# A change to a kernel

A Trainium2 kernel in raw Bass. Each change is traced through the code before it is run; then its result is given, and at the end why.

## The inputs

From the reference program:

~~~python
D_MODEL = 1024
BATCH = 1
SEQ = 256
DEPTH = 2
D_FF = 2816
N_EVEN = (DEPTH + 1) // 2
N_ODD = DEPTH // 2
N_ADA = 9
EPS = 1e-6
NEG_INF = -1e30
Q_BLOCK = 128
CONV_WIDTH = 512
CONV_GROUPS = 8
CONV_TAPS = 3
MLA_HEADS = 8
MLA_NOPE = 64
MLA_ROPE = 32
MLA_V = 64
Q_LORA = 256
KV_LORA = 128
ROPE_THETA = 10000.0
HY_IN = 3 * CONV_WIDTH + Q_LORA + KV_LORA + MLA_ROPE
HY_MIX = CONV_WIDTH + MLA_HEADS * MLA_V
NSA_HEADS = 16
NSA_KV_HEADS = 2
NSA_GROUP = NSA_HEADS // NSA_KV_HEADS
NSA_DK = 64
CMP_BLOCK = 32
CMP_STRIDE = 16
CMP_HID = 128
SLC_BLOCK = 64
N_SEL = 8
WINDOW = 512
FORCE_SCORE = 1e4
NSA_KV_W = 2 * NSA_KV_HEADS * NSA_DK
NSA_IN = NSA_HEADS * NSA_DK + 3 * NSA_KV_W + 3 * NSA_HEADS
N_MIXERS = 2
CONV_WIDTH_2 = 31
N_HEADS = 8
HEAD_DIM = 64
QK_WIDTH = N_HEADS * 2 * HEAD_DIM
V_WIDTH = N_HEADS * 2 * HEAD_DIM
RMS_EPS = 1e-6
SUBLN_EPS = 1e-5
LN_EPS = 1e-5
N_CONV_LAYERS = (DEPTH + 1) // 2
N_ATTN_LAYERS = DEPTH // 2
_drawn_inputs = setup_inputs
def setup_inputs(seed=0):
    out = dict(first_inputs(seed))
    for name, value in second_inputs(seed + 1).items():
        if name != "x":
            out[name + "_2"] = value
    return out
def setup_inputs(seed=0):
    import zlib
    import numpy as np
    out = dict(_drawn_inputs(seed))
    spreads = {}
    factors = {'norm_g': 3.615,
     'hy_q_norm': 8.0,
     'hy_kv_norm': 8.0,
     'nsa_cmp_pe': 21.264,
     'nsa_gate_b': 23.262,
     'attn_lambda_q1_2': 6.694,
     'attn_lambda_q2_2': 3.944,
     'conv_b_pw1_2': 2.667,
     'conv_ln_b_2': 2.809}
    for name, (base, spread) in spreads.items():
        noise = np.random.default_rng([zlib.crc32(name.encode()), seed]).standard_normal(out[name].shape)
        drawn = base * np.exp(spread * noise) if base else spread * noise
        out[name] = __import__('jax').numpy.asarray(drawn.astype(out[name].dtype))
    for name, factor in factors.items():
        out[name] = (out[name] * factor).astype(out[name].dtype)
    return out
~~~

## The kernel

This version passes the check below. Parts that the changes do not touch are left out, as marked.

~~~python
import math
from contextlib import ExitStack
from itertools import groupby
import numpy as np
import concourse.bass as bass
from concourse import mybir
F32 = mybir.dt.float32
F32R = mybir.dt.float32r
BF16 = mybir.dt.bfloat16
I32 = mybir.dt.int32
ALU = mybir.AluOpType
ACT = mybir.ActivationFunctionType
AXX = mybir.AxisListType.X
P = 128
T = 256
TT = T // P
D = 1024
KD = D // P
FF = 2816
STEP = 2 * P
NSTEP = FF // STEP
SLAB = 2048
EPS = 1e-6
DVE_TAPS = 20
NADA = 9
PAIR = 4
# ... lines 27 to 31 left out
def inv_freq():
    half = 16
    return (np.float32(10000.0) ** (-np.arange(half, dtype=np.float32) / np.float32(half))).astype(np.float32)
VEC = {}
def _columns():
    at = 0
# ... lines 38 to 66 left out
    def take(self, name, n=1):
        v = self.get(name, 0)
        self[name] = v + n
        return v
def program(nc, x_in, pos_in, vec_in, con_in, ada_in, stream_in, out):
    ctx = ExitStack()
    with ctx:
        def sb(name, shape, dt=F32):
            return ctx.enter_context(nc.sbuf_tensor(name, shape, dt))
        def ps(name, shape):
            return ctx.enter_context(nc.psum_tensor(name, shape, F32))
        def sem(name):
            return ctx.enter_context(nc.semaphore(name))
# ... lines 80 to 85 left out
        hf = sb("hf", [P, KD, T])
# ... lines 87 to 95 left out
        root = sb("root", [P, TT])
        var = sb("var", [P, 8])
        vec = sb("vec", [P, NVEC])
        cact = sb("cact", [P, 8])
        mod = sb("mod", [P, 2 * NADA * KD])
# ... lines 101 to 106 stand in the diff
        ident_b = sb("ident_b", [P, P], BF16)
        causal_b = sb("causal_b", [P, P], BF16)
        dist_b = sb("dist_b", [P, TT, T], BF16)
        cmp_b = sb("cmp_b", [P, TT, NCMP], BF16)
# ... lines 111 to 116 left out
        vt = sb("vt", [P, TT, D])
        ot = sb("ot", [P, TT, D])
# ... lines 119 to 121 left out
        sums = sb("sums", [P, 3, 8])
        rec = sb("rec", [P, 8])
        gates = sb("gates", [P, TT, 48])
        Y = ps("Y", [P, KD, T])
        AB = ps("AB", [P, 2, 512])
        M = ps("M", [P, 512])
# ... lines 128 to 143 left out
        sq_ready = sem("sq_ready")
        pair_ready = sem("pair_ready")
        y_ready = sem("y_ready")
        stat_ready = sem("stat_ready")
        root_ready = sem("root_ready")
        rstd_ready = sem("rstd_ready")
# ... lines 150 to 157 left out
        dve_link = sem("dve_link")
# ... lines 159 to 173 left out
        p_ready = sem("p_ready")
        t_ready = sem("t_ready")
# ... lines 176 to 182 stand in the diff
        ot_ready = sem("ot_ready")
        turned = sem("turned")
# ... lines 185 to 201 left out
        def v(name, i=0, n=1, rows=slice(None)):
            at = VEC[name][0] + i
            return vec[rows, at:at + n]
        def modv(layer, j, k=0, n=1):
            at = (layer * NADA + j) * KD + k
# ... lines 207 to 213 left out
        for n in range(6):
            layer, j = divmod(n, 3)
            plan.append(("norm", n))
# ... lines 217 to 219 left out
        for n in range(6):
            layer, j = divmod(n, 3)
            plan.append(("norm", 6 + n))
# ... lines 223 to 225 left out
        NSLAB = sum({"ffn": 3 * NSTEP, "hybrid": 14, "nsa": 16, "conformer": 12, "diff": 16}.get(kind, 0)
                    for kind, *_ in plan)
        SQ_DONE, n_sq = {}, 0
        for kind, *a in plan:
            if kind in ("norm", "final", "conformer") or kind == "add" and a[0] >= 6:
# ... lines 231 to 238 stand in the diff
        def score_bank(g, lead):
            b = g % (lead + 1)
            return Y[:, 2 * b:2 * b + 2, :].rearrange("p k t -> p (k t)") if b < 2 else AB[:, 0, :]
        def turn_bank(G):
            return Y[:, 4 + 2 * (G % 2):6 + 2 * (G % 2), :].rearrange("p k t -> p (k t)")
        def out_bank(bt):
            return M if bt % 2 == 0 else N
# ... lines 246 to 249 left out
        blocks = [hf[:, 2 * kv:2 * kv + 2, :].rearrange("p k t -> p (k t)")[:, 0:32 * NCMP] for kv in range(2)]
# ... lines 251 to 255 left out
        def mla_groups():
            gs = []
            for t in range(TT):
# ... lines 259 to 267 left out
        def nsa_groups():
            gs, bt = [], 0
            for t in range(TT):
                for g in range(2):
                    for branch in range(3):
# ... lines 273 to 283 left out
                        else:
                            nk = (t + 1) * P
                            for h in range(0, 8, 2):
# ... lines 287 to 292 left out
                                at = (branch - 1) * P + g * 64
# ... lines 294 to 318 left out
        def result_bank(eng, c, n, b):
            last = c["slab"] - c["ahead"] - 1
            if n % 3 == 1:
                j = last - 3 + b
                eng.wait_ge(used[j % 3], j // 3 + 1)
            elif b < 3:
                eng.wait_ge(y_ready, 3 * (n // 3 * 2 + n % 3 // 2) + b + 1)
            else:
                eng.wait_ge(used[last % 3], last // 3 + 1)
        @block.sync
        def _(sp):
# ... lines 330 to 343 left out
            def begin():
# ... lines 345 to 348 left out
                sp.dma_start(hf[:, :, :].rearrange("p k t -> p (k t)")[:, 0:NCON], con_in).then_inc(con_loaded, 16)
# ... lines 350 to 398 left out
        def _(pe):
# ... lines 400 to 410 left out
            def begin():
                pe.wait_ge(const_ready, 1)
                cols(0)
                stat_tree(hf)
                for q in range(1, 4):
                    cols(q)
            def sums(parts, ones_):
                for i, (done, n, sq) in enumerate(parts):
                    pe.wait_ge(done, n)
                    for t in range(TT):
                        mm = nc.tensor.matmul(M[:, t:t + 1], sq[:, t * P:(t + 1) * P], ones_[:, 0:1],
                                              start=(i == 0 and t == 0), stop=(i == len(parts) - 1),
                                              skip_group_check=True)
                mm.then_inc(stat_ready, 1)
            def spread():
                pe.wait_ge(root_ready, TT * c.take("stat") + TT)
                for t in range(TT):
                    mm = nc.tensor.matmul(N[:, t * P:(t + 1) * P], root[:, t:t + 1].to_broadcast([P, P]),
                                          ident[:, :], start=True, stop=True)
                mm.then_inc(rstd_ready, 1)
            def stat(n_chunks, ones_, base=0):
                s0 = c.take("sq", n_chunks)
# ... lines 433 to 441 stand in the diff
                    c.take("sq", KD)
                elif n >= 6:
                    stat(KD, ones[1024])
                elif n:
                    stat_tree(hf)
# ... lines 447 to 449 left out
            def up(ab, slot, between=None):
                for cc in range(2):
                    if cc and between:
                        between()
                    for k in range(KD):
                        at = k * 2 * P + cc * P
                        mm = mm3(AB[:, ab, cc * T:(cc + 1) * T], hi[slot][:, at:at + P], lo[slot][:, at:at + P],
                                 h_hi[:, k, :], h_lo[:, k, :], k == 0, k == KD - 1)
                mm.then_inc(used[slot], 1)
            def by_chunk(banks):
                js = [c.take("slab") for _ in banks]
                for k in range(KD):
                    wait_h(k)
                    for j, bank in zip(js, banks):
# ... lines 464 to 466 left out
                        for cc in range(2):
                            at = k * 2 * P + cc * P
# ... lines 469 to 473 left out
            def down(slot, t_hi=g_hi, t_lo=g_lo, first=False, last=False):
                for n in range(KD):
                    for cc in range(2):
                        at = cc * D + n * P
# ... lines 478 to 483 left out
            def ffn(f):
                q0, n_ada = ADA_FFN.get(f, (0, 0))
                g0 = c.take("g", NSTEP)
# ... lines 487 to 495 left out
                pe.wait_ge(glo_done, g0 + 1)
                down(ring[2][0], first=True)
                def steps(lo_i, hi_i, ada):
                    with pe.Fori(lo_i, hi_i) as i:
# ... lines 500 to 502 left out
                        pe.wait_ge(gf_done, i + g0)
# ... lines 504 to 507 left out
                        pe.wait_ge(glo_done, i + g0)
# ... lines 509 to 516 left out
                pe.wait_ge(glo_done, g0 + NSTEP)
# ... lines 518 to 538 left out
            def features(outs, paced=False):
                w_hi, w_lo, done = slab()
                for cc in range(2):
                    for k in range(KD):
                        if paced and cc == 0:
                            wait_h(k)
                        at = k * 2 * P + cc * P
# ... lines 546 to 560 left out
            def turn(n_chunks):
                for m in range(n_chunks // 2):
                    bank = result((h_ready, c["h"] + KD - n_chunks + 2 * m + 2))
                    for cc in range(2):
                        for t in range(TT):
                            at = (2 * m + cc) * P
# ... lines 567 to 569 left out
            def attention(groups, lead, beside=None):
                g0 = c.take("grp", len(groups))
# ... lines 572 to 583 left out
                def transposes(g):
# ... lines 585 to 589 left out
                    for u in range(len(gr["units"])):
                        for t in range(gr["tiles"]):
                            at = u * gr["room"] + t * P
# ... lines 593 to 620 left out
            def hybrid():
# ... lines 622 to 633 left out
                for h in range(0, 8, 2):
                    outs = halves(result("a", "d"))
                    for cc in range(2):
                        for r in range(2):
                            at = r * D + (h + cc) * P
# ... lines 639 to 642 left out
                for h in range(0, 8, 2):
                    outs = halves(result("a"))
                    for cc in range(2):
                        at = (h + cc) * P
# ... lines 647 to 649 left out
                for t in range(TT):
                    bank = result("d")
                    vh, vl = (s_[:, 0:8 * P].rearrange("p (h n) -> p h n", h=8)[:, :, 64:128] for s_ in (w_hi, w_lo))
# ... lines 653 to 718 left out
            def diff():
# ... lines 720 to 726 left out
                nc.tensor.matmul(bank[:, 0:2], ones[128][:, :], small[:, 4:6], start=True, stop=True
# ... lines 728 to 731 left out
                pe.wait_ge(ot_ready, TT)
                turn(8)
                out_product()
            steps = {"begin": begin, "norm": norm, "ffn": ffn, "add": add, "final": final, "hybrid": hybrid, "nsa": nsa,
                     "conformer": conformer, "diff": diff}
            for kind, *a in plan:
                if kind in steps:
                    steps[kind](*a)
        @block.gpsimd
# ... lines 741 to 755 stand in the diff
                        pool.wait_ge(dw_part, k - 1)
                    n = TAPS - taps_dve[k]
# ... lines 758 to 761 left out
            for kind, *a in plan:
                if kind == "conformer":
                    diagonals()
                if kind == "norm" and a[0] >= 6:
                    c.take("sq", KD)
                elif kind in ("norm", "final", "conformer"):
                    tree(hf)
                elif kind == "add" and a[0] >= 6:
                    tree(ysq)
                elif kind == "hybrid":
                    c.take("sq", 3)
        @block.scalar
        def _(act):
            c = Count()
            def link(ins):
                act_n = c.take("link") + 1
                ins.then_inc(act_link, 1)
                act.wait_ge(act_link, act_n)
            def split(slot, n):
                if not isinstance(n, int) or n:
                    act.wait_ge(used[slot], n)
                act.wait_ge(raw_in[slot], n * 16 + 16)
                nc.scalar.activation(hi[slot][:, :], raw[slot][:, :], ACT.Copy).then_inc(hi_done[slot], 1)
            def next_slab():
                if c.get("ahead", 0):
                    c["ahead"] -= 1
                else:
                    j = c.take("slab")
                    split(j % 3, j // 3)
# ... lines 791 to 795 left out
            def begin():
                act.wait_ge(vec_loaded, 16)
                nc.scalar.activation(cact[:, :], v("c", 0, 8), ACT.Silu).then_inc(act_ready, 1)
# ... lines 799 to 805 stand in the diff
                        act.wait_ge(x_new, c["x_new"] - KD + k + 1)
                    nc.scalar.activation(hf[:, k, :], x[:, k, :], ACT.Square).then_inc(sq_ready, 1)
            def rope_tables():
                act.wait_ge(rope_in, 1)
                nc.scalar.activation(sin_, qT[:, 1, :], ACT.Sin, scale=small[:, 3:4])
                nc.scalar.activation(cos_, qT[:, 3, :], ACT.Sin).then_inc(rope_ready, 1)
            def norm(n):
                c.take("hh", KD)
                if n in DEFERRED:
                    g = pre_gain(n)
                    for k in range(KD):
                        act.wait_ge(x_new, c["x_new"] - KD + k + 1)
                        nc.scalar.activation(h_hi[:, k, :], x[:, k, :], ACT.Copy, scale=g[:, k:k + 1]
                                             ).then_inc(hh_ready, 1)
                        nc.scalar.activation(hf[:, k, :], x[:, k, :], ACT.Square).then_inc(sq_ready, 1)
                    return
# ... lines 822 to 827 stand in the diff
                        nc.scalar.activation(h_hi[:, k, :], hf[:, k, :], ACT.Identity,
                                             bias=modv(n // 3, 3 * (n % 3), k)).then_inc(hh_ready, 1)
                    else:
                        nc.scalar.activation(h_hi[:, k, :], hf[:, k, :], ACT.Copy).then_inc(hh_ready, 1)
            def g_split(g, to=g_hi):
                act.wait_ge(gf_done, g + 1)
                nc.scalar.activation(to[:, :], gf[:, :], ACT.Copy).then_inc(ghi_done, 1)
            def ffn(f):
                g0 = c.take("g", NSTEP)
# ... lines 837 to 842 left out
                (sa, na), (sb_, nb), (sw, nw) = step_slots(j0)
# ... lines 844 to 850 left out
                def step(i, a_bank, slot_b, n_b, first=False, a=True):
                    if first:
                        split(sb_, i + nb)
                    silu_of(i + (g0 - 1), a_bank, slot_b, n_b)
                    if not first:
                        split(sb_, i + nb)
                    split(sw, i + nw)
                    g_split(i + (g0 - 1))
                    if a:
                        split(sa, i + (na + 1))
# ... lines 861 to 863 left out
                step(NSTEP - 1, AB[:, A, :], sb_, NSTEP - 1 + nb, a=False)
                j = c["slab"] - 2
# ... lines 866 to 871 stand in the diff
                if n >= 6:
                    for b in range(KD // 2):
                        result_bank(act, c, n, b)
# ... lines 875 to 893 stand in the diff
            def ready(j):
                j += c["base"]
# ... lines 896 to 907 left out
            def attention(groups, lead, beside=None):
                g0 = c.take("grp", len(groups))
                b0 = c.take("batch", groups[-1]["batch"] + 1)
                for s_, gr in enumerate(groups):
                    G, bt = g0 + s_, b0 + gr["batch"]
# ... lines 913 to 917 left out
                    for u in range(len(gr["units"])):
                        at = u * gr["room"]
                        ins = nc.scalar.activation(
                            pr[:, G % 3, at:at + gr["nk"]], score_bank(s_, lead)[:, at:at + gr["nk"]], ACT.Exp,
                            bias=nmax[:, G % 4, u:u + 1], accum_out=sums[:, bt % 3, gr["sums"] + u:gr["sums"] + u + 1])
# ... lines 923 to 925 left out
            def turn(n_chunks, gain_=None, first=0):
                for m in range(n_chunks // 2):
                    bk = bank()
                    act.wait_ge(turned, c.take("turned") + 1)
                    for cc in range(2):
                        k = first + 2 * m + cc
                        scale = 1.0 if gain_ is None else gain_
                        nc.scalar.activation(h_hi[:, k, :], halves(bk)[cc], ACT.Copy, scale=scale
                                             ).then_inc(hh_ready, 1)
            def hybrid():
# ... lines 936 to 939 left out
                for n, (to, k1) in enumerate(((0, 2), (2, 1))):
# ... lines 941 to 944 left out
                    for k in range(k1):
                        nc.scalar.activation(hf[:, to + k, :], vt[:, n, k * T:(k + 1) * T], ACT.Square
                                             ).then_inc(sq_ready, 1)
# ... lines 948 to 955 left out
                nc.scalar.activation(z_hi[:, 0:T], hf[:, 3, :], ACT.Copy).then_inc(lat_hi, 1)
                def copy_u(n, j):
# ... lines 958 to 960 left out
                    nc.scalar.activation(silu[:, (n % 2) * T:(n % 2 + 1) * T], bank()[:, 0:T], ACT.Copy
# ... lines 962 to 965 left out
                for h in range(0, 8, 2):
                    passing() if h < 6 else ready(5)
                    read(nc.scalar.activation(qT[0:64, h:h + 2, :].rearrange("p h t -> p (h t)"), bank()[0:64, :],
                                         ACT.Copy))
                next_slab()
                for h in range(0, 8, 2):
                    passing()
                    read(nc.scalar.activation(kT[0:64, h:h + 2, :].rearrange("p h t -> p (h t)"), bank()[0:64, :],
                                         ACT.Copy))
# ... lines 975 to 980 left out
                act.wait_ge(yc_done, 2)
                ready(9)
# ... lines 983 to 988 stand in the diff
                start_mixer()
                for _ in range(3):
                    next_slab()
                for j in range(4):
                    ready(j)
                    read(nc.scalar.activation(qT[:, 2 * j:2 * j + 2, :].rearrange("p k t -> p (k t)"), bank(), ACT.Copy,
                                         scale=0.125))
                    next_slab()
                for kv in range(2):
# ... lines 998 to 1001 left out
                    nc.scalar.activation(t3[0:64, :, :], b3[0:64, :, :], ACT.Copy)
                    nc.scalar.activation(t3[64:128, :, 0:T - 1], b3[64:128, :, 1:T], ACT.Copy
# ... lines 1004 to 1006 left out
                for n in range(2):
# ... lines 1008 to 1012 left out
                    read(nc.scalar.activation(k3[64:128, :, 1, :], b3[64:128, :, :], ACT.Copy))
# ... lines 1014 to 1017 left out
                for kv in range(2):
                    act.wait_ge(blk_ready, kv + 1)
                    nc.scalar.activation((g_hi, z_hi)[kv][:, 0:32 * NCMP], blocks[kv], ACT.Copy).then_inc(cmp_hi, 1)
# ... lines 1021 to 1027 left out
                nc.scalar.activation(kcz[0:64, 0, :], bk[0:64, 0:2 * NCMP], ACT.Copy)
                read(nc.scalar.activation(kcz[64:128, 1, :], bk[64:128, 0:2 * NCMP], ACT.Copy))
                passing()
                read(nc.scalar.activation(vcz[0:NCMP, :], bank()[0:NCMP, 0:128], ACT.Copy))
                for _ in range(3):
                    next_slab()
# ... lines 1034 to 1039 stand in the diff
                start_mixer()
                for _ in range(3):
                    next_slab()
                for j in range(8):
# ... lines 1044 to 1046 left out
                    nc.scalar.activation(silu[:, (j % 2) * T:(j % 2 + 1) * T], bank()[:, T:2 * T], ACT.Sigmoid,
                                         bias=v("b_pw1", 8 + j)).then_inc(u_copied, 1)
                    next_slab()
                for k in range(KD):
                    act.wait_ge(cen_ready, k + 1)
                    nc.scalar.activation(hf[:, k, :], qT[:, k, :], ACT.Square).then_inc(sq_ready, 1)
                operand()
                for k in range(KD + 1):
                    if k < KD:
                        act.wait_ge(ln_u, k + 1)
                        nc.scalar.activation(kT[:, k, :], hf[:, k, :], ACT.Silu, bias=v("ln_b", k)).then_inc(ln_silu, 1)
# ... lines 1058 to 1063 stand in the diff
                start_mixer()
                for _ in range(3):
                    next_slab()
                for j in range(4):
                    ready(j)
                    read(nc.scalar.activation(qT[:, 2 * j:2 * j + 2, :].rearrange("p k t -> p (k t)"), bank(), ACT.Copy,
                                         scale=0.125))
                    next_slab()
                act.wait_ge(kt_zeroed, 2)
                for j in range(4, 8):
# ... lines 1074 to 1076 left out
                    nc.scalar.activation(kz[0:64, h:h + 2, 0, :], b3[0:64, :, :], ACT.Copy)
                    read(nc.scalar.activation(kz[64:128, h:h + 2, 1, :], b3[64:128, :, :], ACT.Copy))
                    next_slab()
                for j in range(8, 12):
                    ready(j)
                    at = (j - 8) * 2 * P
                    read(nc.scalar.activation(vt[:, :, at:at + 2 * P], bank().rearrange("p (a b) -> p a b", a=TT), ACT.Copy))
                    next_slab()
                passing()
                nc.scalar.activation(small[:, 6:8], bank()[:, 0:2], ACT.Exp, scale=float(P)).then_inc(lam_exp, 1)
# ... lines 1087 to 1092 stand in the diff
                     "conformer": conformer, "diff": diff}
            for kind, *a in plan:
                if kind in steps:
                    steps[kind](*a)
        @block.vector
        def _(dve):
            c = Count()
            def link(ins):
                n = c.take("link") + 1
                ins.then_inc(dve_link, 1)
                dve.wait_ge(dve_link, n)
            def split(slot, n):
                dve.wait_ge(hi_done[slot], n + 1)
                nc.vector.tensor_tensor(lo[slot][:, :], raw[slot][:, :], hi[slot][:, :].bitcast(F32),
                                        ALU.subtract).then_inc(lo_done[slot], 1)
            def next_slab():
                if c.get("ahead", 0):
                    c["ahead"] -= 1
                else:
                    j = c.take("slab")
                    split(j % 3, j // 3)
# ... lines 1114 to 1131 left out
            def mod_out(q):
                dve.wait_ge(ada_cols, q + 1)
                at = q * PAIR
                b = vec[:, bass.ds(at + VEC["ada_b"][0], PAIR)]
# ... lines 1136 to 1141 stand in the diff
                nc.vector.memset(small[:, :], 0.0)
                nc.vector.memset(zero_b[:, :], 0.0).then_inc(const_ready, 1)
# ... lines 1144 to 1147 left out
                con = hf[:, :, :].rearrange("p k t -> p (k t)")
# ... lines 1149 to 1151 left out
                nc.vector.tensor_copy(dist_b[:, :, :].rearrange("p a b -> p (a b)"),
                                      con[:, CON["dist"]:CON["dist"] + TT * T])
                nc.vector.tensor_copy(cmp_b[:, :, :].rearrange("p a b -> p (a b)"),
                                      con[:, CON["cmp"]:CON["cmp"] + TT * NCMP])
# ... lines 1156 to 1160 left out
                rstd_of(EPS, copy=False)
# ... lines 1162 to 1197 left out
            def root_of(eps, scale=None):
                dve.wait_ge(stat_ready, c.take("stat") + 1)
                vh, tmp = var[:, 0:TT], var[:, TT:2 * TT]
                link(nc.vector.tensor_scalar(vh, M[:, 0:TT], eps, -0.5, ALU.add, ALU.mult))
                link(nc.vector.tensor_scalar(root[:, :].bitcast(I32), vh.bitcast(I32), -0.5, RSQRT_SEED,
                                             ALU.mult, ALU.add))
                for step in range(3):
                    for t in range(TT):
                        y = root[:, t:t + 1]
                        nc.vector.scalar_tensor_tensor(tmp[:, t:t + 1], y, y, vh[:, t:t + 1], ALU.mult, ALU.mult
                                                       ).then_inc(dve_link, 1)
                    at = c.take("link", TT)
                    last = step == 2 and scale is None
                    for t in range(TT):
                        y = root[:, t:t + 1]
                        dve.wait_ge(dve_link, at + t + 1)
                        nc.vector.scalar_tensor_tensor(y, tmp[:, t:t + 1], 1.5, y, ALU.add, ALU.mult
                                                       ).then_inc(root_ready if last else dve_link, 1)
                    if not last:
                        dve.wait_ge(dve_link, c.take("link", TT) + TT)
                if scale is not None:
# ... lines 1219 to 1224 stand in the diff
                if copy:
                    link(nc.vector.tensor_copy(rstd[:, :], N[:, 0:T]))
            def low_half(n, k):
                dve.wait_ge(hh_ready, c["hh"] + k + 1)
# ... lines 1229 to 1235 stand in the diff
                if n in DEFERRED:
                    c.take("hh", KD)
# ... lines 1238 to 1244 left out
                                                        v("norm_g", n * KD, KD), ALU.add, ALU.mult))
                    g = gain[:, :]
# ... lines 1247 to 1253 stand in the diff
                for k in range(KD + 1):
                    if k < KD:
                        nc.vector.scalar_tensor_tensor(hf[:, k, :], x[:, k, :], g[:, k:k + 1], N[:, 0:T],
                                                       ALU.mult, ALU.mult).then_inc(u_ready, 1)
                    if k:
                        j = k - 1
                        dve.wait_ge(hh_ready, hh0 + k)
                        if n < 6:
                            ins = nc.vector.scalar_tensor_tensor(
                                h_lo[:, j, :], hf[:, j, :], modv(n // 3, 3 * (n % 3), j),
                                h_hi[:, j, :].bitcast(F32), ALU.add, ALU.subtract)
                        else:
                            ins = nc.vector.tensor_tensor(h_lo[:, j, :], hf[:, j, :], h_hi[:, j, :].bitcast(F32),
# ... lines 1267 to 1284 left out
            def gate_lo(g, to_hi=g_hi, to_lo=g_lo):
                dve.wait_ge(ghi_done, g + 1)
                nc.vector.tensor_tensor(to_lo[:, :], gf[:, :], to_hi[:, :].bitcast(F32), ALU.subtract
                                        ).then_inc(glo_done, 1)
            def ffn(f):
                q0, n_ada = ADA_FFN.get(f, (0, 0))
                a0 = c.take("ada0", n_ada)
                g0 = c.take("g", NSTEP)
# ... lines 1293 to 1295 left out
                if f >= 4:
                    root_of(EPS)
                j0 = c.take("slab", 3 * NSTEP - 4) - 1
                (sa, na), (sb_, nb), (sw, nw) = step_slots(j0)
                if f == 0:
                    rope_angles()
                def step(i, a_bank, b_bank, slot_b, n_b, out_, mac_, a, first=False):
                    if first:
                        split(sb_, i + nb)
                    if first and f >= 4:
                        dve.wait_ge(rstd_ready, c["stat"])
                        link(nc.vector.tensor_copy(rstd[:, :], N[:, 0:T]))
                    if f >= 4:
                        gate_scaled(i + (g0 - 1), a_bank, b_bank, slot_b, n_b)
                    else:
# ... lines 1311 to 1324 stand in the diff
                    with dve.Fori(run[0], run[-1] + 1) as i:
                        step(i, AB[:, A, :], AB[:, B, :], sb_, i + nb, *flags)
                j = c["slab"] - 2
                if f >= 4:
                    gate_scaled(g0 + NSTEP - 1, AB[:, A, :], AB[:, B, :], j % 3, j // 3 + 1)
                else:
                    gate_mul(g0 + NSTEP - 1, AB[:, B, :])
                next_slab()
                gate_lo(g0 + NSTEP - 1, z_hi, z_lo)
# ... lines 1334 to 1338 left out
            def add(n):
                c.take("x_new", KD)
                half = 0.5 if n % 3 != 1 else 1.0
                if n < 6:
                    dve.wait_ge(ada_mod, c["mod"])
                    g_src = modv(n // 3, 3 * (n % 3) + 2, 0, KD)
                else:
                    l, j = divmod(n - 6, 3)
# ... lines 1347 to 1356 stand in the diff
                    for k in range(KD):
                        if k % 2 == 0:
                            result_bank(dve, c, n, k // 2)
# ... lines 1360 to 1367 stand in the diff
                        nc.vector.tensor_tensor(hf[:, k, :], hf[:, k, :], N[:, 0:T], ALU.mult).then_inc(dve_link, 1)
                        c.take("link")
                    if 1 <= k <= KD:
                        dve.wait_ge(dve_link, c["link"] - (1 if k < KD else 0))
                        nc.vector.tensor_tensor(x[:, k - 1, :], x[:, k - 1, :], hf[:, k - 1, :], ALU.add
                                                ).then_inc(x_new, 1)
                    if n + 1 in DEFERRED and k >= 2:
# ... lines 1375 to 1381 stand in the diff
                                                       ALU.mult, ALU.mult).then_inc(x_new, 1)
                    if k >= 1:
# ... lines 1384 to 1395 left out
            def reciprocals(bt, n):
                link(nc.vector.tensor_scalar(rec[:, 0:n], sums[:, bt % 3, 0:n], 1e-20, None, ALU.max))
                link(nc.vector.reciprocal(rec[:, 0:n], rec[:, 0:n]))
            def attention(groups, lead, batch, beside=None):
                n = len(groups)
                g0 = c.take("grp", n)
                b0 = c.take("batch", groups[-1]["batch"] + 1)
                for s_ in range(n + lead + 2):
# ... lines 1404 to 1419 left out
                    if s_ >= lead + 2:
                        g = s_ - lead - 2
                        if g == n - 1 or groups[g + 1]["batch"] != groups[g]["batch"]:
                            dve.wait_ge(pv_done, g0 + g + 1)
# ... lines 1424 to 1527 left out
            def nsa():
# ... lines 1529 to 1535 left out
                for kv in range(2):
# ... lines 1537 to 1540 left out
                    for half in range(2):
                        at = kv * 32 + half * 16
# ... lines 1543 to 1596 left out
            def conformer():
# ... lines 1598 to 1602 left out
                def taps(j):
                    n = taps_dve[j]
                    for tap in range(n):
                        for k in (j, j + 1):
                            src = upad[:, k, tap:tap + T]
                            at = c.take("link")
# ... lines 1609 to 1611 left out
                            else:
                                dve.wait_ge(dve_link, at - 1)
                                ins = nc.vector.scalar_tensor_tensor(qT[:, k, :], src, v("w_dw", tap * KD + k),
                                                                     qT[:, k, :], ALU.mult, ALU.add)
                            ins.then_inc(dve_link, 1)
                    dve.wait_ge(dve_link, c["link"])
                    for k in (j, j + 1):
                        dve.wait_ge(dw_part, 2 * (k // 2) + 2)
                        nc.vector.tensor_tensor(qT[:, k, :], qT[:, k, :], Y[:, k, :], ALU.add).then_inc(dw_done, 1)
# ... lines 1621 to 1646 left out
            def diff():
# ... lines 1648 to 1659 left out
                def head_norms(t):
                    sq = hf[:, 4 * t:4 * t + 4, :].rearrange("p k t -> p (k t)")
# ... lines 1662 to 1718 left out
        for half in range(2):
# ... lines 1720 to 1750 left out
        for half in range(2):
# ... lines 1752 to 1803 left out
~~~

## The check

Each version is built for the chip and then run in the instruction-level simulator with its race detector on. The run must end, and the outputs must be finite and agree with the reference within bounds. A version can fail by a data race, a semaphore race, a deadlock, NaN or inf, wrong values, a read of memory that it has not written, or a refusal by the build. The simulator fills memory that was never written with NaN and refuses most reads of bytes that still belong to an earlier tile.

## Change 1, to the kernel above

~~~diff
--- before.py
+++ after.py
@@ -101,6 +101,7 @@
         gain = sb("gain", [P, KD])
         gate = sb("gate", [P, KD])
         gate_bias = sb("gate_bias", [P, KD])
+        eps_ = sb("eps", [P, 2])
         ident = sb("ident", [P, P])
         ones = {n: sb(f"ones{n}", [P, P]) for n in (1024, 256, 128)}
         one = sb("one", [P, 2])
@@ -176,7 +177,7 @@
         pt_ready = sem("pt_ready")
         pv_done = sem("pv_done")
         o_read = sem("o_read")
-        gate_done = sem("gate_done")
+        sqrt_ready = sem("sqrt_ready")
         yg_ready = sem("yg_ready")
         acc_ready = sem("acc_ready")
         up_scaled = sem("up_scaled")
@@ -231,8 +232,8 @@
                 n_sq += KD
             elif kind == "hybrid":
                 n_sq += 3
-            if kind == "norm":
-                SQ_DONE[a[0]] = n_sq
+            if kind == "norm" or kind == "add" and a[0] >= 6:
+                SQ_DONE[kind, a[0]] = n_sq
         ADA_FFN = {0: (4, 10), 1: (16, 10), 2: (26, 8), 3: (34, 2)}
         ADA_MIX = (14, 15)
         LEAD = {"mla": 1, "nsa": 2, "diff": 2}
@@ -433,9 +434,10 @@
                 sums([(sq_ready, s0 + k + 1, hf[:, base + k, :]) for k in range(n_chunks)], ones_)
                 spread()
             def stat_tree(sq):
-                s0, p0 = c.take("sq", KD), c.take("pair", 4)
-                sums([(pair_ready, p0 + 3, sq[:, 0, :]), (pair_ready, p0 + 4, sq[:, 4, :]),
-                      (sq_ready, s0 + 7, sq[:, 6, :]), (sq_ready, s0 + 8, sq[:, 7, :])], ones[1024])
+                s0, p0 = c.take("sq", KD), c.take("pair", 3)
+                sums([(sq_ready, s0 + 5, sq[:, 4, :]), (sq_ready, s0 + 6, sq[:, 5, :]),
+                      (pair_ready, p0 + 3, sq[:, 0, :]), (sq_ready, s0 + 7, sq[:, 6, :]),
+                      (sq_ready, s0 + 8, sq[:, 7, :])], ones[1024])
                 spread()
             def norm(n):
                 if n in DEFERRED:
@@ -741,15 +743,13 @@
         def _(pool):
             c = Count()
             def tree(sq):
-                s0, p0 = c.take("sq", KD), c.take("pair", 4)
+                s0, p0 = c.take("sq", KD), c.take("pair", 3)
                 pool.wait_ge(sq_ready, s0 + 2)
                 nc.gpsimd.tensor_tensor(sq[:, 0, :], sq[:, 0, :], sq[:, 1, :], ALU.add).then_inc(pair_ready, 1)
                 pool.wait_ge(sq_ready, s0 + 4)
                 nc.gpsimd.tensor_tensor(sq[:, 2, :], sq[:, 2, :], sq[:, 3, :], ALU.add).then_inc(pair_ready, 1)
                 pool.wait_ge(pair_ready, p0 + 2)
                 nc.gpsimd.tensor_tensor(sq[:, 0, :], sq[:, 0, :], sq[:, 2, :], ALU.add).then_inc(pair_ready, 1)
-                pool.wait_ge(sq_ready, s0 + 6)
-                nc.gpsimd.tensor_tensor(sq[:, 4, :], sq[:, 4, :], sq[:, 5, :], ALU.add).then_inc(pair_ready, 1)
             def diagonals():
                 for k in range(KD):
                     if k >= 2:
@@ -799,7 +799,13 @@
                 act.wait_ge(x_loaded, 16)
                 act.wait_ge(const_ready, 2)
                 squares()
+                c.take("stat")
                 ahead(1)
+            def deviation():
+                act.wait_ge(stat_ready, c.take("stat") + 1)
+                nc.scalar.activation(root[:, :], M[:, 0:TT], ACT.Sqrt, bias=eps_[:, 0:1]).then_inc(sqrt_ready, 1)
+            def sqrt_table():
+                nc.scalar.activation(eps_[:, 1:2], eps_[:, 0:1], ACT.Sqrt)
             def squares():
                 for k in range(KD):
                     if c.get("x_new"):
@@ -822,6 +828,7 @@
                 u0 = c.take("u", KD)
                 if n:
                     squares()
+                    deviation()
                 for k in range(KD):
                     act.wait_ge(u_ready, u0 + k + 1)
                     if n < 6:
@@ -866,6 +873,9 @@
                 silu_of(g0 + NSTEP - 1, AB[:, A, :], j % 3, j // 3 + 1)
                 next_slab()
                 g_split(g0 + NSTEP - 1, z_hi)
+                if f >= 4:
+                    c.take("stat")
+                sqrt_table()
                 ahead()
             def add(n):
                 c.take("x_new", KD)
@@ -875,19 +885,12 @@
                         for k in (2 * b, 2 * b + 1):
                             bias = v("b_pw2", k) if n == 7 else 0.0
                             nc.scalar.activation(ysq[:, k, :], Y[:, k, :], ACT.Square, bias=bias).then_inc(sq_ready, 1)
-                        if b == 0:
-                            act.wait_ge(gate_done, n - 5)
-                        for k in (2 * b, 2 * b + 1):
-                            if n == 7:
-                                nc.scalar.activation(hf[:, k, :], Y[:, k, :], ACT.Identity, scale=gate[:, k:k + 1],
-                                                     bias=gate_bias[:, k:k + 1]).then_inc(yg_ready, 1)
-                            else:
-                                nc.scalar.activation(hf[:, k, :], Y[:, k, :], ACT.Copy, scale=gate[:, k:k + 1]
-                                                     ).then_inc(yg_ready, 1)
+                    deviation()
             def final():
                 for k in range(KD):
                     act.wait_ge(x_new, c["x_new"] - KD + k + 1)
                     nc.scalar.activation(hf[:, k, :], x[:, k, :], ACT.Square).then_inc(sq_ready, 1)
+                deviation()
                 c.take("x_new", KD)
             def start_mixer():
                 c["base"] = c["slab"] - c["ahead"]
@@ -983,6 +986,8 @@
                 for k in range(4):
                     nc.scalar.activation(h_hi[:, k, :], hf[:, 4 + k, :], ACT.Copy).then_inc(hh_ready, 1)
                 turn(4, first=4)
+                c.take("stat", 2)
+                sqrt_table()
                 next_slab()
                 ahead()
             def nsa():
@@ -1034,6 +1039,7 @@
                 attention(nsa_groups(), LEAD["nsa"])
                 operand()
                 turn(8)
+                sqrt_table()
                 next_slab()
                 ahead()
             def conformer():
@@ -1058,6 +1064,8 @@
                     if k:
                         act.wait_ge(ln_silu, k)
                         nc.scalar.activation(h_hi[:, k - 1, :], kT[:, k - 1, :], ACT.Copy).then_inc(hh_ready, 1)
+                c.take("stat")
+                sqrt_table()
                 next_slab()
                 ahead()
             def diff():
@@ -1087,6 +1095,7 @@
                 attention(diff_groups(), LEAD["diff"])
                 operand()
                 turn(8, gain_=gain[:, 0:1])
+                sqrt_table()
                 next_slab()
                 ahead()
             steps = {"begin": begin, "norm": norm, "ffn": ffn, "add": add, "final": final, "hybrid": hybrid, "nsa": nsa,
@@ -1136,6 +1145,7 @@
                 nc.vector.tensor_tensor(mod[:, bass.ds(at, PAIR)], M[:, 0:PAIR], b, ALU.add).then_inc(ada_mod, 1)
             def begin():
                 nc.vector.memset(one[:, :], 1.0)
+                nc.vector.memset(eps_[:, :], EPS)
                 for n, t in ones.items():
                     nc.vector.memset(t[:, :], 1.0 / n)
                 nc.vector.memset(pr[:, :, :], 0.0)
@@ -1219,6 +1229,24 @@
                     for t in range(TT):
                         nc.vector.tensor_scalar(root[:, t:t + 1], root[:, t:t + 1], scale, None, ALU.mult
                                                 ).then_inc(root_ready, 1)
+            def root_of_sqrt():
+                c.take("stat")
+                vh, tmp = var[:, 0:TT], var[:, TT:2 * TT]
+                dve.wait_ge(sqrt_ready, c.take("sqrt") + 1)
+                nc.vector.tensor_scalar(vh, M[:, 0:TT], EPS, -0.5, ALU.add, ALU.mult).then_inc(dve_link, 1)
+                c.take("link")
+                link(nc.vector.reciprocal(root[:, :], root[:, :]))
+                for t in range(TT):
+                    y = root[:, t:t + 1]
+                    nc.vector.scalar_tensor_tensor(tmp[:, t:t + 1], y, y, vh[:, t:t + 1], ALU.mult, ALU.mult
+                                                   ).then_inc(dve_link, 1)
+                at = c.take("link", TT)
+                for t in range(TT):
+                    y = root[:, t:t + 1]
+                    dve.wait_ge(dve_link, at + t + 1)
+                    nc.vector.scalar_tensor_tensor(y, tmp[:, t:t + 1], 1.5, y, ALU.add, ALU.mult
+                                                   ).then_inc(root_ready, 1)
+                dve.wait_ge(rstd_ready, c["stat"])
             def rstd_of(eps, scale=None, copy=True):
                 root_of(eps, scale)
                 dve.wait_ge(rstd_ready, c["stat"])
@@ -1229,7 +1257,7 @@
                 nc.vector.scalar_tensor_tensor(h_lo[:, k, :], x[:, k, :], pre_gain(n)[:, k:k + 1],
                                                h_hi[:, k, :].bitcast(F32), ALU.mult, ALU.subtract).then_inc(h_ready, 1)
             def square_sum(n):
-                dve.wait_ge(sq_ready, SQ_DONE[n])
+                dve.wait_ge(sq_ready, SQ_DONE["norm", n])
                 nc.vector.tensor_reduce(rstd[:, :], hf[:, :, :].rearrange("p k t -> p t k"), AXX, ALU.add
                                         ).then_inc(acc_ready, 1)
             def norm(n):
@@ -1247,7 +1275,7 @@
                 else:
                     g = pre_gain(n)
                 if n:
-                    rstd_of(EPS, copy=False)
+                    root_of_sqrt()
                 u0 = c.take("u", KD)
                 hh0 = c.take("hh", KD)
                 c.take("h", KD)
@@ -1311,14 +1339,14 @@
                         gate_mul(i + (g0 - 1), b_bank)
                     if not first:
                         split(sb_, i + nb)
+                    split(sw, i + nw)
+                    gate_lo(i + (g0 - 1))
                     if out_:
                         mod_out(i + (q0 - 2))
+                    if a:
+                        split(sa, i + (na + 1))
                     if mac_:
                         mac(0, i + (q0 - 1), i + (a0 - 1))
-                    split(sw, i + nw)
-                    gate_lo(i + (g0 - 1))
-                    if a:
-                        split(sa, i + (na + 1))
                 step(1, y_bank(0), y_bank(1), (j0 - 1) % 3, (j0 - 1) // 3 + 1, False, n_ada > 0, True, first=True)
                 for flags, run in groupby(range(2, NSTEP), lambda i: (i <= n_ada + 1, i <= n_ada, i < NSTEP - 1)):
                     run = list(run)
@@ -1347,10 +1375,7 @@
                     g_src = v("mix_post", l * KD, KD) if j == 1 else v("ffn_post", (2 * l + j // 2) * KD, KD)
                 if n == 7:
                     link(nc.vector.tensor_scalar(gate[:, :], g_src, half, None, ALU.mult))
-                    nc.vector.tensor_tensor(gate_bias[:, :], gate[:, :], v("b_pw2", 0, KD), ALU.mult
-                                            ).then_inc(gate_done, 1)
-                elif n >= 6:
-                    nc.vector.tensor_scalar(gate[:, :], g_src, half, None, ALU.mult).then_inc(gate_done, 1)
+                    link(nc.vector.tensor_tensor(gate_bias[:, :], gate[:, :], v("b_pw2", 0, KD), ALU.mult))
                 else:
                     link(nc.vector.tensor_scalar(gate[:, :], g_src, half, None, ALU.mult))
                 if n < 6:
@@ -1360,8 +1385,14 @@
                         nc.vector.scalar_tensor_tensor(x[:, k, :], Y[:, k, :], gate[:, k:k + 1], x[:, k, :],
                                                        ALU.mult, ALU.add).then_inc(x_new, 1)
                     return
-                rstd_of(EPS, copy=False)
                 yg0 = (n - 6) * KD
+                for k in range(KD):
+                    if k % 2 == 0:
+                        dve.wait_ge(sq_ready, SQ_DONE["add", n] - KD + k + 2)
+                    nc.vector.tensor_scalar(hf[:, k, :], Y[:, k, :], gate[:, k:k + 1],
+                                            gate_bias[:, k:k + 1] if n == 7 else None, ALU.mult,
+                                            *([ALU.add] if n == 7 else [])).then_inc(yg_ready, 1)
+                root_of_sqrt()
                 for k in range(KD + 2):
                     if k < KD:
                         dve.wait_ge(yg_ready, yg0 + k + 1)
@@ -1375,7 +1406,7 @@
                         low_half(n + 1, k - 2)
             def final():
                 c.take("x_new", KD)
-                rstd_of(EPS, copy=False)
+                root_of_sqrt()
                 for k in range(KD + 1):
                     if k < KD:
                         nc.vector.scalar_tensor_tensor(x[:, k, :], x[:, k, :], v("final_g", k), N[:, 0:T],
~~~

### Trace

1. Hunks in order.
- `eps_`, SBUF [P, 2], 8 bytes a partition.
- Semaphore `gate_done` goes; `sqrt_ready` comes.
- `SQ_DONE` is keyed by (kind, n) and also holds adds with n >= 6.
- PE `stat_tree` and Pool `tree`: three pair sums per tree instead of four, five parts summed into M.
- ACT `begin` counts one stat. New `deviation` reads M[:, 0:TT] and writes `root`. New `sqrt_table` writes `eps_[:, 1:2]`.
- ACT `norm`, `add`, `final` call `deviation`; `add` loses its gate wait and its `hf` writes.
- ACT `ffn`, `hybrid`, `nsa`, `conformer`, `diff` add stat counts and `sqrt_table`.
- DVE `begin` sets `eps_`; `root_of_sqrt` is new and used in `norm`, `add`, `final`.
- DVE `ffn` step: `mod_out`, `mac` and the splits change order.
- DVE `add` scales Y by `gate` into `hf` itself.

2. `eps_`. `nc.vector.memset(eps_[:, :], EPS)` sets both columns before `memset(zero_b...).then_inc(const_ready, 1)` on the same FIFO engine. ACT `begin` runs `act.wait_ge(const_ready, 2)` before any `deviation` or `sqrt_table`. Every read finds written bytes. Column 1 is touched only by ACT afterwards and never read.

3. Tree counts. Does any wait still expect four pairs? First tree: p0 = 0, Pool posts 1 (0+1), 2 (2+3), 3 (all four), and its third add waits `p0 + 2`. PE waits `p0 + 3` = 3. Second tree: p0 = 3, final value 6. Both sides take 3. Chunks 4 to 7 are read raw after `s0 + 5` to `s0 + 8`; the ACT squares post in order. Every chunk is summed exactly once.

4. M accumulation. `start=(i == 0 and t == 0)` falls on chunk 4, column 0. By the Trainium skill's PSUM page that clears the bits of the whole bank in the written quadrants, so column 1 at i = 0 overwrites and parts 1 to 4 add. The sum is whole.

5. Stat numbering on ACT. ACT must count every stat. `begin` counts 1, as DVE `rstd_of` there. Norms 1 to 5 and other non-deferred norms: one inside `deviation`. `ffn` with f >= 4 counts one, matching `if f >= 4: root_of(EPS)`. Add n >= 6 and final: one each. Hybrid takes 2, matching its two square groups (`((0, 2), (2, 1))`). Conformer takes 1 beside one KD group of squares; its PE lines are left out, so a second stat there cannot be excluded by a printed line. No squares are posted in the printed nsa or diff ACT code. The printed counts agree.

6. `sqrt_ready`. ACT posts one per `deviation`; DVE takes one per `root_of_sqrt`. ACT norm: `if n: squares(); deviation()` after the deferred return. DVE norm: `if n: root_of_sqrt()` on its matching path. Adds 6 to 11 and final pair likewise. Only ACT increments it, so no other increment can meet the wait.

7. Is M read by two engines at once, or `root` overwritten early? ACT reads M after `stat_ready`; DVE reads M only after `sqrt_ready`, posted when that activation completes. That separates the two reads of one bank. PE cannot rewrite M first: `spread` waits `root_ready`, which follows the DVE read. As for `root`, the previous `spread` matmuls read it before the next `sums` matmul posts `stat_ready`, and matmuls complete in program order by the TensorE page. Closed by `pe.wait_ge(root_ready, ...)` and that order.

8. `root_of_sqrt` by hand, link count L. `vh` posts L+1 and is counted; reciprocal posts L+2 and `link` waits L+2, so both `vh` and `root` have landed. The two `tmp` instructions post L+3 and L+4; at = L+2; the final ones wait L+3 and L+4. Each posts `root_ready`, TT = 2 in all, as PE wants. Values: y = 1/sqrt(var+eps), vh = -0.5(var+eps), y(1.5 + y·y·vh): one Newton step, correct. A mean square plus EPS is positive, so there is no NaN. PSUM input, a `[P, 1]` SBUF bias and Sqrt are legal on ACT.

9. DVE `add`, n = 6. `SQ_DONE["add", 6] - KD + k + 2`: k = 0 waits for the first two squares, k = 2 for four, k = 6 for all eight. Y bank b holds chunks 2b and 2b+1, so DVE enters a bank after ACT has left it, while ACT reads the next bank; no collision. PE's writes of that bank precede the squares through `result_bank(act, ...)`. Norm 0 is counted in `SQ_DONE` although its squares are issued in `begin`, so totals agree.

10. `gate` and `hf` in that loop. Both gate branches now use `link`, and `gate_bias` is linked for n == 7, so the pointer scalars have landed; they are fp32. Earlier ACT accesses to `hf` precede its squares on the FIFO queue, hence `sq_ready`. Conformer's statistic reads of `hf` end before the `rstd_ready` that DVE awaited. The later multiply waits `yg_ready, yg0 + k + 1`: with yg0 = 0, k = 0 needs 1, k = 7 needs 8; n = 11 starts at 40. DVE posts all eight itself before `root_of_sqrt`, so nothing hangs. When PE next writes Y, the next operand comes after these reads through `x_new` and `h_ready`.

11. Wait removed with `gate_done`: ACT no longer reads `gate`, so nothing needs it. ACT `add` ends in `deviation`, which needs PE `sums`, which needs only squares already issued and Pool. No cycle.

12. The `ffn` reorder. Old order: `mod_out`, `mac`, `split(sw)`, `gate_lo`, `split(sa)`. New: `split(sw)`, `gate_lo`, `mod_out`, `split(sa)`, `mac`. Arguments are unchanged: at i = 2, `mod_out(q0)`, `mac(0, q0 + 1, a0 + 1)`; at i = 1 `out_` is False. `mod_out` q still precedes `mac` q+1. Last ada trip for f = 2 and 3: i = n_ada + 1 runs only `mod_out(q0 + n_ada - 1)`. Moving `gate_lo` earlier relaxes PE. Could `mac` behind `split(sa)` close a cycle? `split(sa)` waits `hi_done`, from ACT after `used[sa]` and `raw_in[sa]`. A cycle needs PE's column product, or an ada load, to stand ahead of that slab's release or load and to wait on this trip's `mac`. Those PE and SP lines are left out; the printed lines show no such edge. It stays open.

13. `sqrt_table` writes the same column, `eps_[:, 1:2]`, again and again on one engine, with no reader of that column and no semaphore. It posts nothing that a count depends on. Its stored value is irrelevant.

14. Weighing. No printed line yields a wrong value or an unordered access. The riskiest new access is the DVE read of Y beside ACT's squares, closed by `dve.wait_ge(sq_ready, SQ_DONE["add", n] - KD + k + 2)`. What remains is a possible hang from the late `mac`, ranked first among the doubts, then an unseen extra stat in the conformer. The forecast is a pass.

Verdict before the run: it passes the check (chance of passing: 78 in 100).

### Result

The version passed the check. It also gave the right result on a Trainium2 chip.

## Why change 1 passed

A near version failed with a data race:

~~~text
PsumBankConflict: PSUM bank conflict (core 0): Activation READ(M) and the earlier DVE READ(M) both use PSUM bank 6, partitions 0-31, and nothing orders them: the earlier instruction is DVE instruction #256 and engine Activation is only synchronized with DVE instructions through #254.
Prior Instruction I-11506 : DVE TensorScalarPtr wait:S[stat_ready]>=2 out=[dt.float32@var_set:[[8, 128], [1, 2]]] in=[dt.float32@M_set:[[512, 128], [1, 2]], 0.000001, -0.5] op0=AluOpType.add reverse0=False op1=AluOpType.mult reverse1=False apply_transpose=False is_tensor_scalar_addr=False is_scalar_tensor_tensor=False is_tensor_tensor_scan=False negate_second_output=False  update:S[dve_link]++1
[cut]
~~~

From that version to this one:

~~~diff
--- before.py
+++ after.py
@@ -233,6 +233,6 @@
             elif kind == "hybrid":
                 n_sq += 3
-            if kind == "norm":
-                SQ_DONE[a[0]] = n_sq
+            if kind == "norm" or kind == "add" and a[0] >= 6:
+                SQ_DONE[kind, a[0]] = n_sq
         ADA_FFN = {0: (4, 10), 1: (16, 10), 2: (26, 8), 3: (34, 2)}
         ADA_MIX = (14, 15)
@@ -1231,8 +1231,9 @@
                                                 ).then_inc(root_ready, 1)
             def root_of_sqrt():
-                dve.wait_ge(stat_ready, c.take("stat") + 1)
+                c.take("stat")
                 vh, tmp = var[:, 0:TT], var[:, TT:2 * TT]
-                link(nc.vector.tensor_scalar(vh, M[:, 0:TT], EPS, -0.5, ALU.add, ALU.mult))
                 dve.wait_ge(sqrt_ready, c.take("sqrt") + 1)
+                nc.vector.tensor_scalar(vh, M[:, 0:TT], EPS, -0.5, ALU.add, ALU.mult).then_inc(dve_link, 1)
+                c.take("link")
                 link(nc.vector.reciprocal(root[:, :], root[:, :]))
                 for t in range(TT):
@@ -1257,5 +1258,5 @@
                                                h_hi[:, k, :].bitcast(F32), ALU.mult, ALU.subtract).then_inc(h_ready, 1)
             def square_sum(n):
-                dve.wait_ge(sq_ready, SQ_DONE[n])
+                dve.wait_ge(sq_ready, SQ_DONE["norm", n])
                 nc.vector.tensor_reduce(rstd[:, :], hf[:, :, :].rearrange("p k t -> p t k"), AXX, ALU.add
                                         ).then_inc(acc_ready, 1)
@@ -1388,5 +1389,5 @@
                 for k in range(KD):
                     if k % 2 == 0:
-                        result_bank(dve, c, n, k // 2)
+                        dve.wait_ge(sq_ready, SQ_DONE["add", n] - KD + k + 2)
                     nc.vector.tensor_scalar(hf[:, k, :], Y[:, k, :], gate[:, k:k + 1],
                                             gate_bias[:, k:k + 1] if n == 7 else None, ALU.mult,
~~~

The most exposed place is `M`, now read by two engines in each deviation: ACT's `ACT.Sqrt` and DVE's `vh` instruction in `root_of_sqrt`. It holds because `dve.wait_ge(sqrt_ready, c.take("sqrt") + 1)` stands before the `tensor_scalar` on `M[:, 0:TT]`, and `sqrt_ready` is posted by the ACT read itself, on completion.

In the near version (hunk 2) DVE read `M` after `stat_ready` and waited on `sqrt_ready` only afterwards. Both reads were released by the same `stat_ready`. The message names exactly that pair: the DVE instruction I-11506 with `wait:S[stat_ready]>=2`, the Activation READ(M), PSUM bank 6, partitions 0-31.

The rule comes from the message and from the Trainium skill's PSUM page: two engines on one bank and quadrant collide, reads against reads included.

The same exposure exists on Y in `add`, where ACT squares and DVE scales the same bank. `result_bank(dve, ...)` (hunk 4) ordered DVE after PE only. The passing line waits `SQ_DONE["add", n] - KD + k + 2`, so ACT has left bank k // 2; hunk 1 supplies the count. That this would have raised the next conflict is likely, not run. In the adds with n >= 6 of the kernel before the change, ACT did both Y reads itself, and `M` was read there by DVE alone through `root_of`.

The trace in hindsight. Step 7 decided it, and step 9 closed the Y side; the cause is the one the near version's message confirms.

Step 7 is false in "DVE reads M only after `sqrt_ready`": `root_of` still reads `M` after `stat_ready`, and `mod_out` reads `M[:, 0:PAIR]` after `ada_cols`. The statement holds for `root_of_sqrt`, which is what the finding needs.

The other counts recompute: three pair posts per tree, link posts L+1 to L+4 with waits at L+2, L+3 and L+4, and `yg0` of 40 for n = 11.

Two doubts rested on left-out lines: a second conformer stat in step 5 and the late `mac` cycle in step 12. The passing run settles both for this program. Step 10's claim about conformer reads of `hf` also rested on lines not printed. Step 1 is false where it gives `nsa` and `diff` stat counts: the diff adds only `sqrt_table()` to those two, and in `ffn` the count is taken only for f >= 4, as step 5 has it.

To carry over. When a change gives a second engine a read of a PSUM bank and quadrant, check that one engine's read waits until the other's has completed, as here on a semaphore posted by the other's read, not merely on the producer's semaphore that releases both.
